# A change to a kernel

A Trainium2 kernel in raw Bass. Each change is traced through the code before it is run; then its result is given, and at the end why.

## The inputs

From the reference program:

~~~python
D_MODEL = 1024
BATCH = 1
SEQ = 512
DEPTH = 2
D_NSA = 512
D_LRU = 512
D_CONV = 512
D_MIX = D_NSA + D_LRU + D_CONV
HEAD_DIM = 64
N_HEADS = D_NSA // HEAD_DIM
N_KV = 2
N_REP = N_HEADS // N_KV
KV_W = N_KV * HEAD_DIM
L_CMP = 32
S_CMP = 16
CMP_HIDDEN = 256
L_SLC = 64
K_SEL = 16
WINDOW = 512
Q_BLOCK = 128
N_BRANCH = 3
ROPE_THETA = 10000.0
LRU_BLOCKS = 8
LRU_BLOCK_W = D_LRU // LRU_BLOCKS
LRU_CONV = 4
LRU_C = 8.0
CONV_K = 31
EPS = 1e-6
NEG = -1e30
FORCE = 1e4
COL_SIZES = (D_NSA, KV_W, KV_W, KV_W, KV_W, KV_W, KV_W, N_HEADS * N_BRANCH,
             D_NSA, D_LRU, D_LRU, D_CONV, D_CONV, D_CONV)
N_IN = D_NSA * 2 + KV_W * 6 + N_HEADS * N_BRANCH + D_LRU * 2 + D_CONV * 3
GRID_W = 64
MEM_LEN = 256
NEG_2 = -1e30
A_HEADS = 8
A_KV_HEADS = 2
B_HEADS = 8
B_KV_HEADS = 2
B_WINDOW = 128
C_HEADS = 8
C_Q_RANK = 256
C_KV_RANK = 128
C_NOPE = 64
C_ROPE = 32
C_V = 64
D_HEADS = 8
D_WIN_R = 8
D_WIN_C = 16
X_HEADS = 4
X_HEAD_DIM = 128
IN_AB = sum(AB_SIZES)
def setup_inputs(seed=0):
    out = dict(first_inputs(seed))
    for name, value in second_inputs(seed + 1).items():
        if name != "x":
            out[name + "_2"] = value
    return out
def setup_inputs(seed=0):
    import zlib
    import numpy as np
    out = dict(_drawn_inputs(seed))
    spreads = {}
    factors = {'norm_g': 3.485,
     'b_gate': 8.0,
     'cmp_pos': 8.0,
     'lru_b_a': 8.0,
     'lru_b_i': 8.0,
     'conv_dw_b': 3.587,
     'conv_ln_g': 6.511,
     'conv_ln_b': 7.163,
     'g_mix_2': 3.475,
     'g_qa_2': 8.0,
     'g_ka_2': 8.0,
     'sink_b_2': 64.0,
     'g_cq_2': 8.0,
     'g_ckv_2': 8.0,
     'rpb_d_2': 6.407,
     'g_xq_2': 7.287,
     'g_mem_2': 4.42}
    for name, (base, spread) in spreads.items():
        noise = np.random.default_rng([zlib.crc32(name.encode()), seed]).standard_normal(out[name].shape)
        drawn = base * np.exp(spread * noise) if base else spread * noise
        out[name] = __import__('jax').numpy.asarray(drawn.astype(out[name].dtype))
    for name, factor in factors.items():
        out[name] = (out[name] * factor).astype(out[name].dtype)
    return out
~~~

## The kernel

This version passes the check below. Parts that the changes do not touch are left out, as marked.

~~~python
from contextlib import ExitStack
import numpy as np
import concourse.bass as bass
from concourse import mybir
F32 = mybir.dt.float32
F32R = mybir.dt.float32r
I32 = mybir.dt.int32
ALU = mybir.AluOpType
ACT = mybir.ActivationFunctionType
AX = mybir.AxisListType
P = 128
T = 512
NT = T // P
D = 1024
DC = D // P
LAYERS = 2
HD = 64
# ... lines 18 to 21 left out
CONV_K = 31
# ... lines 23 to 26 left out
MEM = 256
EPS = 1e-6
# ... lines 29 to 32 left out
RAW_RING = 7
# ... lines 34 to 39 left out
SUMS = 24
# ... lines 41 to 44 left out
class Strip:
    def __init__(self, part, kind, idx, weight, layer, col, chunks, operand, width=P, cols=T, twice=False, stat=None):
        self.part, self.kind, self.idx, self.weight, self.layer = part, kind, idx, weight, layer
        self.col, self.width, self.chunks, self.operand, self.cols = col, width, chunks, operand, cols
        self.twice, self.stat = twice, stat
        self.whole = kind in ("cmp1", "cmp2")
        self.columns = np.arange(col, col + width)
        if kind in HEAD_KINDS:
            first = col - P * idx + HD * idx
            self.columns = np.concatenate([np.arange(first, first + HD), np.arange(first + 4 * HD, first + 5 * HD)])
class Piece:
    def __init__(self, at, k, m, w, strip):
        self.at, self.k, self.m, self.w, self.strip = at, k, m, w, strip
        self.whole = strip.whole
        self.pool = strip.part[0] not in ("A", "B", "PW", "OUT") and not (strip.part[0] in ("XK", "XV") and k)
def plan():
    strips = []
    def add(*a, **k):
        strips.append(Strip(*a, **k))
    for l in range(LAYERS):
        for c in range(4):
            for kind in ("z_lru", "u_lru", "glu_b", "glu_a", "z_conv"):
                add(("A", l), kind, c, "w_in", l, COLS[kind] + P * c, DC, ("h1", l))
# ... lines 68 to 70 left out
        for kind, *i in b:
            if kind == "c":
                add(("B", l), "cmp1", tuple(i), "cmp_w1", (l, i[0]), P * i[1], 16, ("cmp", l, i[0]), cols=2 * N_CMP)
            elif kind == "d":
                add(("B", l), "cmp2", i[0], "cmp_w2", (l, i[0]), 0, 2, ("hid", l, i[0]), width=HD, cols=2 * N_CMP, twice=True)
            else:
                add(("B", l), kind, i[0], "w_in", l, COLS[kind] + P * i[0], DC, ("h1", l))
# ... lines 78 to 84 stand in the diff
                base = 768 * m
                add(("AB", m), "kn" if m == 0 else "kr", 0, "w_in_ab_2", 0, base + 512, DC, ("h2", l))
                for c in range(4):
                    add(("AB", m), "qn" if m == 0 else "qr", c, "w_in_ab_2", 0, base + P * c, DC, ("h2", l))
                add(("AB", m), "v", 0, "w_in_ab_2", 0, base + 640, DC, ("h2", l))
            for c in range(DC):
                add(("OUT2", l), "resid", c, "w_out_ab_2", 0, P * c, DC, ("mix2", l), stat=("h3", l))
        else:
            for c in range(2):
                add(("DN", 0), "cq", c, "w_in_cd_2", 0, P * c, DC, ("h2", l))
            add(("DN", 0), "ckv", 0, "w_in_cd_2", 0, 256, DC, ("h2", l))
            add(("DN", 0), "krope", 0, "w_in_cd_2", 0, 320, DC, ("h2", l), width=96)
            for half in range(2):
                for kind, col in (("qd", 416), ("kd", 928), ("vd", 1440)):
                    for c in range(2):
                        add(("DN", half), kind, c, "w_in_cd_2", 0, col + P * (2 * half + c), DC, ("h2", l))
# ... lines 101 to 104 left out
            for c in range(DC):
                add(("OUT2", l), "resid", c, "w_out_cd_2", 0, P * c, DC, ("mix2", l), stat=("h3", l))
        for c in range(4):
            add(("XK", l), "xk", c, "w_xkv_2", l, P * c, DC, ("mem", l), cols=MEM)
        for c in range(4):
            add(("XV", l), "xv", c, "w_xkv_2", l, 512 + P * c, DC, ("mem", l), cols=MEM)
        for c in range(4):
            add(("XQ", l), "xq", c, "w_xq_2", l, P * c, DC, ("h3", l))
        for c in range(DC):
            add(("XO", l), "resid", c, "w_xo_2", l, P * c, 4, ("mix3", l), stat=("h4", l))
        for half in range(2):
            for j in range(FH):
                f = FH * half + j
                add(("FF", l, half), "gate", j, "w_gate_up_2", l, P * f, DC, ("h4", l))
                add(("FF", l, half), "up", j, "w_gate_up_2", l, FF + P * f, DC, ("h4", l))
            for c in range(DC):
                add(("DOWN", l, half), "resid", c, ("w_down_2", half), l, P * c, FH, ("act", l, half),
                    stat=None if half == 0 else ("h2", l + 1) if l + 1 < LAYERS else ("final", 0))
    at, pieces = 0, []
    for n, s in enumerate(strips):
        s.n, s.pieces = n, []
        s.out = 2 * s.width if s.twice else s.width
        for k in range(0, s.chunks, CUT):
            m = min(CUT, s.chunks - k)
            s.pieces.append(len(pieces))
            pieces.append(Piece(at, k, m, s.out, s))
            at += P * m * s.out
    return strips, pieces, at
def part_range(strips, part):
    ns = [s.n for s in strips if s.part == part]
    return range(ns[0], ns[-1] + 1)
PARAMS = []
for _l in range(LAYERS):
# ... lines 138 to 141 left out
PARAMS += [(("lru_lam", 0), 4), (("lru_lam", 1), 4), (("g_qa", 0), 1), (("g_ka", 0), 1), (("sink", 0), 8), (("g_cq", 0), 2), (("g_ckv", 0), 1),
           (("final_g", 0), 8), (("g_final", 0), 8)]
PARAM_AT = {}
# ... lines 145 to 149 left out
CONSTS = [("ident", P), ("ones", P), ("halves", P), ("rot", P), ("causal", T), ("cmp_mask", NT * CMP_PAD), ("cmp_any", 1), ("inv_freq", 1)]
# ... lines 151 to 160 left out
def build(nc, stream, x_in, mem_in, pos_in, par_in, const_in, extra_in, lruw_in, bias_in, out, counts):
    STRIPS, PIECES, _ = plan()
    new = {}
    first_pass = counts is None
    with ExitStack() as ctx:
        def sb(name, shape, dt=F32):
            return ctx.enter_context(nc.sbuf_tensor(name, shape, dt))
# ... lines 168 to 172 left out
        def mark(topic, key=None, by=1):
            seen = new.setdefault(topic, {})
            seen["#"] = seen.get("#", 0) + by
            assert key is None or key not in seen, (topic, key)
            if key is not None:
                seen[key] = seen["#"]
            return sem(topic), by
        def after(topic, key=None):
            if key is None:
                return sem(topic), new[topic]["#"]
            if first_pass:
                return sem(topic), 1
            return sem(topic), counts[topic][key]
# ... lines 186 to 188 left out
        x_t = sb("x_t", [P, DC, T])
# ... lines 190 to 201 left out
        rstd = sb("rstd", [P, T])
# ... lines 203 to 207 left out
        PAD = CONV_K - 1
        CONV_W = 4 * (PAD + T)
        conv_area = sb("conv_area", [P, CONV_W + 4 * T + T])
        u_conv = conv_area[:, 0:CONV_W].rearrange("p (c t) -> p c t", c=4)
# ... lines 212 to 217 left out
        bank = [ctx.enter_context(nc.psum_tensor(f"bank{i}", [P, T], F32)) for i in range(8)]
# ... lines 219 to 221 left out
        def PR(name, l=0, i=0, w=1):
            a, _ = PARAM_AT[(name, l)]
            return par[:, a + i:a + i + w]
        ident = C("ident")
# ... lines 226 to 248 left out
        def tiles(part):
# ... lines 250 to 276 left out
            elif kind in ("A2", "B2", "C2", "D2"):
                half = part[1]
                heads = range(8) if kind in ("A2", "B2") else range(4)
                for j in range(len(heads) // 2):
                    for i in range(NT):
                        for r in range(2):
# ... lines 283 to 285 left out
                            ks, mask, sink, scale, yc = slice(0, T), None, None, HD ** -0.5, j
# ... lines 287 to 296 left out
                            elif kind == "C2":
                                rows = slice(0, 96)
                                q = qk(side_hi, side_lo, h, rows, qs)
                                v, kchunk, scale, yc = h, 4 + h, 96 ** -0.5, 2 * half + j
# ... lines 301 to 309 left out
            else:
                for pair in range(2):
                    for i in range(NT):
                        for r in range(2):
# ... lines 314 to 317 left out
                            out.append(dict(q=q, k=k, nk=MEM, mask=None, scale=P ** -0.5, sink=None, gate=None,
# ... lines 319 to 324 left out
        mem_t = conv_area[:, 0:DC * MEM].rearrange("p (c t) -> p c t", c=DC)
# ... lines 326 to 330 left out
        sq, sq_sum = [acc[:, 0, :], acc[:, 1, :]], acc[:, 2, :]
        mem_sq, mem_sq_sum = [tmp(0, MEM), tmp(1, MEM)], tmp(2, MEM)
# ... lines 333 to 367 left out
        for s in STRIPS:
            s.units = []
            for u in rope_units(s):
                s.units.append(len(UNITS))
                UNITS.append(u)
        PROGRAM = [("tables",)]
# ... lines 374 to 380 stand in the diff
                            ("attend", ("A2", 0)), ("tables2", "1d"), ("strips", ("AB", 1)), ("end",),
                            ("attend", ("B2", 0))]
            else:
                PROGRAM += [("norm", ("h2", l), "g_mix", l), ("tables2", "c")]
                for half in range(2):
                    PROGRAM += ([("bias", 1)] if half else []) + [("strips", ("DN", half)), ("end",), ("attend", ("D2", half))]
                for half in range(2):
                    PROGRAM += [("strips", ("C", half)), ("end",)]
                    if half == 1:
                        PROGRAM += [("mem", l)]
                    PROGRAM += [("attend", ("C2", half))]
            PROGRAM += [("split", ("mix2", l), (7,)), ("strips", ("OUT2", l)), ("strips", ("XK", l)), ("strips", ("XV", l)),
                        ("norm", ("h3", l), "g_xq", l), ("strips", ("XQ", l)), ("end",), ("attend", ("X2", l)),
                        ("split", ("mix3", l), (2, 3)), ("strips", ("XO", l)), ("norm", ("h4", l), "g_ffn", l)]
            for half in range(2):
                PROGRAM += [("strips", ("FF", l, half)), ("strips", ("DOWN", l, half))]
        PROGRAM += [("final",)]
        FACTOR = {}
        for l in range(LAYERS):
            FACTOR.update({("A", l): ("h1", l), ("AB", 0) if l == 0 else ("DN", 0): ("h2", l), ("XK", l): ("mem", l),
                           ("XQ", l): ("h3", l), ("FF", l, 0): ("h4", l)})
        SOURCE = {}
        for s in STRIPS:
            if s.stat is not None:
                SOURCE.setdefault(s.stat, {})[s.idx] = s.n
        LAST_USE = {("h2", 0): part_range(STRIPS, ("OUT", 1))[-1], ("h1", 1): part_range(STRIPS, ("OUT", 0))[-1],
                    ("h2", 1): part_range(STRIPS, ("FF", 0, 1))[-1]}
        for l in range(LAYERS):
            LAST_USE[("h3", l)] = part_range(STRIPS, ("OUT2", l))[-1]
            LAST_USE[("h4", l)] = part_range(STRIPS, ("XO", l))[-1]
        DEFER = {PROGRAM[i][1] for i in range(len(PROGRAM) - 1) if PROGRAM[i][0] == "strips" and PROGRAM[i + 1][0] == "norm"
                 and PROGRAM[i][1][0] in ("OUT", "XO", "DOWN")}
        BEFORE_ATTENTION = {PROGRAM[i][1] for i in range(len(PROGRAM) - 1) if PROGRAM[i][0] == "strips" and PROGRAM[i + 1][0] == "end"
                            and PROGRAM[i][1][0] != "PW"}
        FOLLOWS = {}
        for i, step in enumerate(PROGRAM):
            if step[0] == "attend":
                FOLLOWS[step[1]] = next(part_range(STRIPS, st[1])[0] for st in PROGRAM[i:] if st[0] == "strips")
# ... lines 419 to 422 left out
        for step in PROGRAM:
            if step[0] == "attend":
                ts = tiles(step[1])
                family = {"NSA": ("mix", step[1][1]), "X2": ("mix3", step[1][1]), "A2": ("mix2", 0), "B2": ("mix2", 0)}.get(step[1][0], ("mix2", 1))
                for t in ts:
                    t["a"], t["g"] = at_tile, at_group
                    t["first"], t["last"] = t["pos"] == 0, t["pos"] == t["size"] - 1
                    at_tile += 1
                    at_group += t["last"]
# ... lines 432 to 435 left out
        for i, step in enumerate(PROGRAM):
            if step[0] == "end":
                PROGRAM[i] = ("end", ENDS)
# ... lines 439 to 453 left out
        def mixed_chunk(name, k):
            if name[0] == "mix":
                return (4, 0, 8)[k // 4] + k % 4
            return (k + 4) % 8 if name == ("mix2", 1) else k
        def extras(part):
            ex = {}
            def at(i, *stage):
                ex.setdefault(i, []).append(stage)
            kind = part[0]
            if kind == "NSA":
                l = part[1]
                at(8, "ln_sum", l)
                at(10, "ln_mean", l)
                at(12, "ln_spread", l)
                for c in range(4):
                    at(14 + c, "ln_centre", l, c)
                    at(44 + c, "ln_scale", l, c)
                    at(96 + c // 2, "ln_silu", l, c)
                    at(98 + c // 2, "ln_split", l, c)
                    at(66 + c, "split", ("mix", l), c)
                at(35, "ln_var", l)
                at(37, "ln_factor", l)
                at(41, "ln_spread_factor", l)
                for j in range(3):
                    at(24 * (j + 1) + 10, "split", ("mix", l), 4 + j)
            elif kind == "B2":
                for k in range(4):
                    at(4 + k, "split", ("mix2", 0), k)
                for j in range(3):
                    at(8 * (j + 1) + 8, "split", ("mix2", 0), 4 + j)
            elif part == ("C2", 1):
                for k in range(6):
                    at(2 + k, "split", ("mix2", 1), k)
                at(16, "split", ("mix2", 1), 6)
            elif kind == "X2":
                for k in range(2):
                    at(16 + k, "split", ("mix3", part[1]), k)
# ... lines 491 to 500 stand in the diff
                return vraw[0], (0, 1)
            if s.kind == "v_w":
                return vraw[1], (2, 3)
            if s.kind == "vd":
                return vraw[s.idx], (2 * s.idx, 2 * s.idx + 1)
            if s.kind == "ukv":
# ... lines 507 to 524 left out
        def sums(t):
            at = 136 + t["size"] * (t["g"] % (SUMS // t["size"]))
            return small[:, at:at + t["size"]], small[:, at + SUMS:at + SUMS + t["size"]]
        def MX(a):
            return col(40 + a % E_RING)
        def score_bank(t):
            return bank[1 + t["a"] % SCORE_BANKS][:, 0:t["nk"]]
# ... lines 532 to 542 left out
        def stages(n, rng, *after_strip):
            for i, stage in enumerate(after_strip):
                if n - 1 - i >= rng[0]:
                    stage(n - 1 - i)
        def flush(rng, *after_strip):
            for n in range(rng[-1] + 1, rng[-1] + 1 + len(after_strip)):
                for i, stage in enumerate(after_strip):
                    if rng[0] <= n - 1 - i <= rng[-1]:
# ... lines 551 to 553 left out
        def _(sp):
            sp.dma_start(par[:, :], par_in).then_inc(*mark("par_in", 0, 16))
            def load(p):
                q = PIECES[p]
                at, m, w = q.at, q.m, q.w
                if p >= RAW_RING:
                    last = p - RAW_RING
                    sp.wait_ge(*after("weights_used" if PIECES[last].whole else split_topic(last), last))
                sp.dma_start(w_raw[:, p % RAW_RING, 0:m * w], stream[at:at + P * m * w].rearrange("(p f) -> p f", p=P)
# ... lines 563 to 565 left out
            for c in range(DC):
                sp.dma_start(x_t[:, c, :], x_in[P * c:P * c + P, :]).then_inc(*mark(f"x_in{c}", c, 16))
# ... lines 568 to 573 left out
            for c in range(DC):
# ... lines 575 to 578 left out
        def _(pe):
# ... lines 580 to 582 left out
                return pe.matmul(dst, w[1], m[0], start=False, stop=stop)
            def factor_sum(name):
                _, total, nt, at, _, _, _ = sums_of(name)
                if name == ("h1", 0):
                    pe.wait_ge(*after("const_in", 0))
                pe.wait_ge(*after("squares_added", (name, DC - 1)))
# ... lines 589 to 600 stand in the diff
                    pe.wait_ge(*after("strip_taken", n - 2))
                dst = bank[n % 2][0:s.out, 0:s.cols]
                for p in s.pieces:
                    k0, m, w = PIECES[p].k, PIECES[p].m, PIECES[p].w
                    if s.whole:
                        pe.wait_ge(*after(f"weights_in{p % RAW_RING}", p))
                    else:
                        pe.wait_ge(*after(split_topic(p), p))
                    for k in range(k0, k0 + m):
                        if between is not None and k == s.chunks // 2:
                            between()
# ... lines 612 to 624 left out
            def side(n):
# ... lines 626 to 630 left out
                if s.n in TURNS:
# ... lines 632 to 635 left out
                    for b in range(s.cols // P):
                        ins = pe.transpose(bank[4 + s.turn % 2][:, P * b:P * b + P], src[:, P * b:P * b + P], ident)
                    ins.then_inc(*mark("v_turned", s.turn))
                if s.kind == "cmp2" and s.idx == 1:
                    pe.wait_ge(*after("strip_taken", n))
                    for g in range(2):
                        ins = pe.transpose(bank[6][0:N_CMP, HD * g:HD * g + HD], vcr[0:HD, N_CMP * g:N_CMP * g + N_CMP], ident[0:HD, 0:HD])
                    ins.then_inc(*mark("vc_turned", s.layer[0]))
                if s.kind == "u_lru":
# ... lines 645 to 650 left out
                    pe.matmul(bank[4][:, :], lruw[:, c, :], xc, start=True, stop=True)
                    pe.matmul(bank[5][:, :], lruw[:, 4 + c, :], xc, start=True, stop=True).then_inc(*mark("lru_mm", (l, c)))
                if s.kind == "g":
                    l = s.layer
                    pe.wait_ge(*after("gates_sig", l))
                    for i in range(NT):
                        ins = pe.transpose(bank[6][:, 24 * i:24 * i + 24], gsb[:, P * i:P * i + P], ident[0:24, 0:24])
# ... lines 658 to 697 left out
            def attend(part):
                ts, between = ATT[part], extras(part)
# ... lines 700 to 704 left out
                def turn(t):
# ... lines 706 to 709 left out
                    for b, (_, rows) in enumerate(t["pv"]):
                        ins = pe.transpose(bank[4 + a % 2][0:rows, P * b:P * b + P], E[a % E_RING][:, P * b:P * b + rows], ident)
                    ins.then_inc(*mark("probs_turned", a))
                def values(t):
                    a, g, w, r = t["a"], t["g"], t["width"], 2 * t["pos"] // t["size"]
                    pe.wait_ge(*after("probs_copied", a))
                    if t["first"] and g >= 2:
                        pe.wait_ge(*after("outputs_taken", g - 2))
                    dst = bank[6 + g % 2][HD * r:HD * r + HD, 0:P] if w == HD else bank[6 + g % 2][:, P * r:P * r + P]
# ... lines 719 to 723 left out
                for i in range(len(ts) + VALUE_LAG + 1):
# ... lines 725 to 730 left out
                    for stage in between.get(i, ()):
                        extra_stage(*stage)
            def extra_stage(kind, l, c=None):
                if kind in ("ln_sum", "ln_var"):
                    pe.wait_ge(*after("ln_added" if kind == "ln_sum" else "ln_squares", l))
                    for i in range(NT):
                        ins = pe.matmul(bank[0][:, i:i + 1], u_conv[:, 0, PAD + P * i:PAD + P * i + P], C("ones")[:, 0:1], start=True, stop=True)
                    ins.then_inc(*mark(kind, l))
                elif kind in ("ln_spread", "ln_spread_factor"):
                    pe.wait_ge(*after("ln_mean" if kind == "ln_spread" else "ln_factor", l))
                    f = LN_MEAN if kind == "ln_spread" else LN_R
                    for i in range(NT):
                        ins = pe.matmul(bank[0][:, P * i:P * i + P], f[:, i:i + 1].to_broadcast([P, P]), ident, start=True, stop=True)
# ... lines 744 to 746 left out
            def pe_end(k):
                pe.drain().then_inc(*mark("part_ended_pe", ("P", k)))
                pe.wait_ge(*after("part_ended_act", ("A", k)))
                pe.wait_ge(*after("part_ended", ("D", k)))
            seen = set()
            for step in PROGRAM:
                kind = step[0]
                if kind == "strips":
                    rng = part_range(STRIPS, step[1])
                    name = FACTOR.get(step[1])
                    for n in rng:
                        between = None
                        if name is not None and n < rng[0] + 2:
                            between = lambda: (factor_sum, factor_spread)[n - rng[0]](name)
                            if name not in SOURCE:
                                between = None if n == rng[0] else (lambda: factor_sum(name))
                        strip(n, STRIPS[n].operand not in seen, between)
                        if name is not None and n == rng[0] + 1 and name not in SOURCE:
                            factor_spread(name)
                        seen.add(STRIPS[n].operand)
                        stages(n, rng, side, late, later)
                    flush(rng, side, late, later)
                elif kind == "attend":
# ... lines 770 to 779 stand in the diff
            def split_to(p_end):
                while state["split"] <= min(p_end, len(PIECES) - 1):
                    p = state["split"]
                    state["split"] += 1
                    if PIECES[p].whole:
                        continue
                    m, w, j = PIECES[p].m, PIECES[p].w, SLOT_OF[p]
# ... lines 787 to 789 left out
                    act.activation(w_hi[:, j, 0:m * w], w_raw[:, p % RAW_RING, 0:m * w], ACT.Copy
                                   ).then_inc(*mark("weights_high", p))
            def high(name, k, src, scale=1.0):
                act.activation(operand(name, k)[0], src, ACT.Copy, scale=scale).then_inc(*mark("operand_high", (name, k)))
            def square(name, c, src):
                buf, total, nt, _, _, _, _ = sums_of(name)
                if c >= 3:
                    act.wait_ge(*after("squares_added", (name, c - 2)))
                act.activation(total if c == 0 else buf[c % 2], src, ACT.Square).then_inc(*mark("squares", (name, c)))
            def norm(name, g, l, last):
# ... lines 800 to 819 stand in the diff
            def factor_copy(name):
                _, _, nt, _, _, _, _ = sums_of(name)
                act.wait_ge(*after("factor_spread", name))
                act.activation(mstd if name[0] == "mem" else rstd[:, :], bank[7][:, 0:P * nt], ACT.Copy).then_inc(*mark("factor_in", name))
            def evac(n):
                s = STRIPS[n]
                k = s.kind
# ... lines 827 to 833 left out
                elif k == "g":
                    act.wait_ge(*after("strip_taken", n))
                    act.activation(gsb, gsb, ACT.Sigmoid, bias=PR("b_gate", s.layer)[0:24, :]).then_inc(*mark("gates_sig", s.layer))
# ... lines 837 to 841 left out
                elif k == "cmp1":
                    kv, c = s.idx
                    act.wait_ge(*after("strip_taken", n))
                    act.activation(hid[:, c, :], hid[:, c, :], ACT.Silu).then_inc(*mark("cmp_silu", (s.layer, c)))
                elif k == "pw2":
                    act.wait_ge(*after("strip_taken", n))
# ... lines 848 to 853 stand in the diff
                        if c == 0:
                            act.wait_ge(*after("mem_in", l))
                        high(("mem", l), c, mem_t[:, c, :], PR("g_mem", l, c))
                        square(("mem", l), c, mem_t[:, c, :])
                elif k == "cmp2" and s.idx == 0:
                    act.wait_ge(*after("strip_taken", n))
                    act.activation(kc_hi[:, :, 0:N_CMP], kcr.rearrange("p (g n) -> p g n", g=2), ACT.Copy
                                   ).then_inc(*mark("kc_high", s.layer[0]))
                elif k in ("qd", "kd", "xq", "xk"):
                    act.wait_ge(*after("strip_taken", n))
                    hi, _ = direct(s)
                    act.activation(hi, raw[n % 2][:, 0:s.cols], ACT.Copy).then_inc(*mark("direct_high", n))
                elif k == "ukv":
                    act.wait_ge(*after("strip_taken", n))
                    i = s.idx
                    act.activation(side_hi[0:HD, 4 + i, :], vraw4[0:HD, i, :], ACT.Copy)
                    act.activation(side_hi[HD:96, 4 + i, :], krb[HD:96, :], ACT.Copy).then_inc(*mark("direct_high", n))
# ... lines 871 to 876 left out
            def side(n):
# ... lines 878 to 884 left out
                if s.kind == "u_lru":
                    l, c = s.layer, s.idx
                    act.wait_ge(*after("lru_mm", (l, c)))
                    act.activation(lr, bank[4][:, :], ACT.Sigmoid, bias=PR("lru_b_a", l, c)).then_inc(*mark("lru_r", (l, c)))
                    act.activation(li, bank[5][:, :], ACT.Sigmoid, bias=PR("lru_b_i", l, c)).then_inc(*mark("lru_gates", (l, c)))
                    act.wait_ge(*after("lru_r", (l, c)))
                    act.wait_ge(*after("decay", 0))
                    act.activation(la, lr, ACT.Exp, scale=sp8n[:, 4 * l + c:4 * l + c + 1]).then_inc(*mark("lru_a", (l, c)))
                    act.activation(lr, lr, ACT.Tanh, scale=sp8[:, 4 * l + c:4 * l + c + 1]).then_inc(*mark("lru_th", (l, c)))
            def roped(n):
                s = STRIPS[n]
                for u in s.units:
                    dst = UNITS[u][1]
                    if isinstance(dst, int):
                        rows = 96 if s.kind == "uq" else P
                        act.wait_ge(*after("roped", u))
                        act.activation(side_hi[0:rows, dst, :], rr[0:rows, :], ACT.Copy).then_inc(*mark("roped_high", u))
# ... lines 902 to 914 left out
            def attend(part):
                ts, between = ATT[part], extras(part)
                def exps(t):
# ... lines 918 to 921 left out
                    total, sinks = sums(t)
                    p = t["pos"]
                    act.activation(e, e, ACT.Exp, bias=m, scale=-1.0, accum_out=total[:, p:p + 1]).then_inc(*mark("exps", a))
                    if t["sink"] is not None:
                        act.activation(sinks[:, p:p + 1], t["sink"], ACT.Exp, bias=m).then_inc(*mark("sinks", a))
                def copy(t):
# ... lines 928 to 932 left out
                    act.activation(PT[a % PT_RING][0:rows, 0:n], bank[4 + a % 2][0:rows, 0:n], ACT.Copy).then_inc(*mark("probs_copied", a))
# ... lines 934 to 966 left out
            def act_end(k):
                act.drain().then_inc(*mark("part_ended_act", ("A", k)))
                act.wait_ge(*after("part_ended_pe", ("P", k)))
                act.wait_ge(*after("part_ended", ("D", k)))
            act.wait_ge(*after("par_in", 0))
            for at, step in enumerate(PROGRAM):
                kind = step[0]
                if kind == "tables":
                    act.wait_ge(*after("lam_abs", 0))
                    act.activation(small[:, 8:16], small[:, 0:8], ACT.Exp, scale=-1.0).then_inc(*mark("lam_exp", 0))
                    split_to(last_of(0))
                elif kind == "norm":
                    l = step[3]
                    if step[1][0] == "h1":
                        act.dma_start(lruw, lruw_in[l].rearrange("c p m -> p c m")).then_inc(*mark("lruw_in", l, 16))
                    norm(step[1], step[2], l, PROGRAM[at - 1][1] if PROGRAM[at - 1][0] == "strips" else None)
# ... lines 983 to 995 left out
                elif kind == "mem":
                    l = step[1]
                    act.dma_start(mem_t, mem_in.rearrange("(c p) t -> p c t", p=P)).then_inc(*mark("mem_in", l, 16))
                elif kind == "strips":
                    rng = part_range(STRIPS, step[1])
                    most = last_of(rng[-1]) if step[1] in BEFORE_ATTENTION else len(PIECES)
                    for n in rng:
                        split_to(min(last_of(n + 1), most))
                        if n == rng[0] and step[1] in FACTOR:
                            factor_root(FACTOR[step[1]])
                            split_to(last_of(n + 2))
                            factor_copy(FACTOR[step[1]])
                            if step[1] == ("DN", 0):
                                load_bias(0)
                        if step[1] in DEFER and n == rng[-1]:
                            break
                        evac(n)
                        split_to(min(last_of(n + 2), last_of(n) + SPLIT_RING, most))
                        stages(n, rng, side, late, later)
                        if step[1] == ("A", 0) and n == rng[0] + 6:
                            sines()
                    else:
                        flush(rng, side, late, later)
                elif kind == "attend":
                    attend(step[1])
                elif kind == "split":
                    for k in step[2]:
# ... lines 1023 to 1031 stand in the diff
            def settle(ins):
                ins.then_inc(*mark("dve_step"))
                dve.wait_ge(*after("dve_step"))
            def split_to(p_end):
                while state["split"] <= min(p_end, len(PIECES) - 1):
                    p = state["split"]
                    state["split"] += 1
# ... lines 1039 to 1052 left out
            def add_squares(name, c):
                buf, total, _, _, _, _, _ = sums_of(name)
                if c:
                    if c == 1:
                        dve.wait_ge(*after("squares", (name, 0)))
                    dve.wait_ge(*after("squares", (name, c)))
                    dve.tensor_tensor(total, total, buf[c % 2], ALU.add).then_inc(*mark("squares_added", (name, c)))
                    dve.wait_ge(*after("squares_added", (name, c)))
            def norm(name, g, l, last):
                for c in range(DC):
                    low(name, c, x_t[:, c, :], PR(g, l, c))
                if name not in SOURCE:
                    split_to(last_of(first_strip(name) + 1))
                    for c in range(DC):
                        add_squares(name, c)
                if last in DEFER:
                    for n in part_range(STRIPS, last)[-2:]:
# ... lines 1070 to 1083 stand in the diff
                return dve.tensor_tensor(dst, bank[n % 2][0:rows, 0:s.cols], f[0:rows, 0:s.cols], ALU.mult)
            def evac(n):
                s = STRIPS[n]
                k = s.kind
                dve.wait_ge(*after("weights_used", last_of(n)))
                src = bank[n % 2]
                if k in ("z_lru", "z_conv", "z_nsa"):
                    c = s.idx + {"z_nsa": 0, "z_lru": 4, "z_conv": 8}[k]
                    scaled(n, ybuf[:, c, :]).then_inc(*mark("strip_taken", n))
                elif k == "u_lru":
# ... lines 1094 to 1096 left out
                    w = lambda j: PR("lru_conv_w", l, 4 * c + j)
                    settle(dve.tensor_scalar(xc, u_lru[:, 0:T], w(0), PR("lru_conv_b", l, c), ALU.mult, ALU.add))
# ... lines 1099 to 1105 left out
                elif k == "glu_a":
                    l, c = s.layer, s.idx
                    u = u_conv[:, c, PAD:]
# ... lines 1109 to 1144 left out
                elif k == "resid":
                    dve.tensor_tensor(x_t[:, s.idx, :], src[:, :], x_t[:, s.idx, :], ALU.add).then_inc(*mark("strip_taken", n))
# ... lines 1147 to 1171 left out
            def head_factor(n):
                w, size, v, r, t = head_sums(n)
                dve.wait_ge(*after("head_sum", n))
                dve.tensor_scalar(v, bank[2][:, 0:NT * w], 1.0 / size, EPS, ALU.mult, ALU.add).then_inc(*mark("head_mean", n))
# ... lines 1176 to 1181 left out
            def head_norm(n):
                s = STRIPS[n]
                dve.wait_ge(*after("head_spread", n))
                if s.kind in ("qn", "kn"):
                    g, v = PR("g_qa" if s.kind == "qn" else "g_ka"), HN(n)
                    dve.scalar_tensor_tensor(out=v, in0=v, scalar=g, in1=bank[6][:, :], op0=ALU.mult, op1=ALU.mult).then_inc(*mark("head_normed", n))
                    dve.wait_ge(*after("head_normed", n))
                else:
                    for c in range(2 if s.kind == "cq" else 1):
                        g = PR("g_cq", 0, c) if s.kind == "cq" else PR("g_ckv")
                        v = LAT(s.kind, c)
                        dve.scalar_tensor_tensor(out=v, in0=v, scalar=g, in1=bank[6][:, :], op0=ALU.mult, op1=ALU.mult).then_inc(*mark("lat_in", (s.kind, c)))
# ... lines 1194 to 1197 left out
            def side(n):
                s = STRIPS[n]
                if ends_norm(s):
                    head_factor(n)
                if s.kind not in ("qn", "kn"):
                    rope(n)
                if s.kind == "cmp1" and s.idx == (0, 1):
# ... lines 1205 to 1210 stand in the diff
                        name = ("mem", s.part[1])
                        low(name, s.idx, mem_t[:, s.idx, :], PR("g_mem", s.part[1], s.idx))
                        add_squares(name, s.idx)
                if n in TURNS:
                    i, heads = s.turn, turn_src(s)[1]
                    dve.wait_ge(*after("v_turned", i))
                    src = bank[4 + i % 2]
# ... lines 1218 to 1225 left out
                if s.kind in ("qd", "kd"):
                    dve.wait_ge(*after("bias_in", s.part[1]))
                    b = bias_t[:, s.idx + (2 if s.kind == "kd" else 0), :, :]
                    m = extra("colmask").unsqueeze(1).to_broadcast([P, 15, GRID])
                    settle(dve.scalar_tensor_tensor(out=b, in0=b, scalar=float(HD) ** 0.5, in1=m, op0=ALU.mult, op1=ALU.add))
                if s.kind == "cmp2" and s.idx == 1:
                    dve.wait_ge(*after("vc_turned", s.layer[0]))
                    settle(dve.tensor_copy(vcz[0:N_CMP, :, :], bank[6][0:N_CMP, 0:P].rearrange("p (g d) -> p g d", g=2)))
                if s.kind == "g":
                    l = s.layer
                    dve.wait_ge(*after("gates_turned", l))
                    settle(dve.tensor_copy(gates[:, :, :].rearrange("p i g -> p (i g)"), bank[6][:, 0:NT * 24]))
                    g0 = gates[:, 0, :].rearrange("p (h b) -> p h b", b=3)[:, :, 0]
                    dve.tensor_scalar(g0, g0, C("cmp_any"), None, ALU.mult)
            def rope(n):
                s = STRIPS[n]
                for u in s.units:
# ... lines 1243 to 1246 left out
                    table = {("AB", 0): "2d", ("AB", 1): "1d", ("DN", 0): "c"}.get(s.part)
# ... lines 1248 to 1251 left out
                    settle(dve.tensor_tensor(rt[0:rows, :], bank[3][0:rows, :], sin_t[0:rows, :], ALU.mult))
# ... lines 1253 to 1294 left out
            def attend(part):
                ts, between = ATT[part], extras(part)
# ... lines 1297 to 1305 left out
                        ins = dve.tensor_scalar(e, x, -t["scale"], None, ALU.mult, ALU.min, accum_out=MX(a))
# ... lines 1307 to 1311 left out
                def normed(t):
                    a = t["a"]
                    total, sinks = (x[:, t["pos"]:t["pos"] + 1] for x in sums(t))
# ... lines 1315 to 1346 left out
            def extra_stage(kind, l, c=None):
                if kind == "split":
                    low(l, c, mixed(l, c))
                elif kind == "ln_mean":
                    dve.wait_ge(*after("ln_sum", l))
                    dve.tensor_scalar(LN_MEAN, bank[0][:, 0:NT], 1.0 / 512, None, ALU.mult).then_inc(*mark("ln_mean", l))
                elif kind == "ln_centre":
                    dve.wait_ge(*after("ln_spread", l))
                    dve.tensor_tensor(acc[:, c, :], acc[:, c, :], bank[0][:, :], ALU.subtract).then_inc(*mark("ln_centred", (l, c)))
                elif kind == "ln_factor":
                    dve.wait_ge(*after("ln_var", l))
                    dve.tensor_scalar(LN_V, bank[0][:, 0:NT], 1.0 / 512, EPS, ALU.mult, ALU.add).then_inc(*mark("ln_mean_square", l))
# ... lines 1359 to 1364 left out
                elif kind == "ln_scale":
                    dve.wait_ge(*after("ln_spread_factor", l))
                    dve.tensor_tensor(acc[:, c, :], acc[:, c, :], bank[0][:, :], ALU.mult).then_inc(*mark("ln_scaled", (l, c)))
                elif kind == "ln_split":
                    low(("un", l), c, acc[:, c, :])
            def dve_end(k):
                dve.drain().then_inc(*mark("part_ended", ("D", k)))
# ... lines 1372 to 1414 left out
            def decay():
                dve.wait_ge(*after("par_in", 0))
                lam = PR("lru_lam", 0, 0, 8)
# ... lines 1418 to 1428 left out
            dve.memset(u_conv[:, :, 0:PAD], 0.0)
            for at, step in enumerate(PROGRAM):
# ... lines 1431 to 1434 left out
                elif kind == "norm":
                    l = step[3]
                    norm(step[1], step[2], l, PROGRAM[at - 1][1] if PROGRAM[at - 1][0] == "strips" else None)
                    if step[1][0] == "h1":
# ... lines 1439 to 1444 left out
                elif kind == "strips":
                    rng = part_range(STRIPS, step[1])
                    most = last_of(rng[-1]) if step[1] in BEFORE_ATTENTION else len(PIECES)
                    for n in rng:
                        split_to(min(last_of(n + 1), most))
                        if n == rng[0] and step[1] in FACTOR:
                            factor(FACTOR[step[1]])
                            split_to(last_of(n + 2))
                            dve.wait_ge(*after("factor_in", FACTOR[step[1]]))
                        evac(n)
                        if step[1] in DEFER and n == rng[-1]:
                            break
                        split_to(min(last_of(n + 2), last_of(n) + SPLIT_RING, most))
                        stages(n, rng, side, late, later)
# ... lines 1459 to 1464 stand in the diff
                    attend(step[1])
                elif kind == "split":
                    for k in step[2]:
# ... lines 1468 to 1479 stand in the diff
                    for c in range(DC):
                        dve.scalar_tensor_tensor(out=ybuf[:, c, :], in0=x_t[:, c, :], scalar=PR("g_final", 0, c), in1=rstd[:, :],
                                                 op0=ALU.mult, op1=ALU.mult).then_inc(*mark("y_out", c))
        @block.gpsimd
        def _(pool):
            def settle(ins):
                ins.then_inc(*mark("pool_step"))
                pool.wait_ge(*after("pool_step"))
# ... lines 1488 to 1496 left out
            for l in range(LAYERS):
                for c in range(2):
                    pool.wait_ge(*after("glu", (l, c)))
                    w = lambda j: PR("dw_w", l, CONV_K * c + j)
                    a = acc[:, c, :]
                    pool.tensor_scalar(a, u_conv[:, c, 0:T], w(0), PR("dw_b", l, c), ALU.mult, ALU.add).then_inc(*mark("tap_done"))
                    for j in range(1, CONV_K):
                        pool.wait_ge(*after("tap_done"))
                        pool.tensor_scalar(tap, u_conv[:, c, j:j + T], w(j), None, ALU.mult).then_inc(*mark("tap_done"))
# ... lines 1506 to 1510 left out
                s = [u_conv[:, c, PAD:] for c in range(4)]
# ... lines 1512 to 1529 left out
def shape_constants():
# ... lines 1531 to 1538 left out
    named = dict(
        ident=np.eye(P, dtype=f), ones=np.ones((P, P), f), halves=(d[:, None] // HD == d[None, :] // HD).astype(f),
# ... lines 1541 to 1586 left out
def pack_params(a):
# ... lines 1588 to 1590 left out
    def put(name, l, v):
        at, w = PARAM_AT[(name, l)]
# ... lines 1593 to 1649 left out
~~~

## The check

Each version is built for the chip and then run in the instruction-level simulator with its race detector on. The run must end, and the outputs must be finite and agree with the reference within bounds. A version can fail by a data race, a semaphore race, a deadlock, NaN or inf, wrong values, a read of memory that it has not written, or a refusal by the build. The simulator fills memory that was never written with NaN and refuses most reads of bytes that still belong to an earlier tile.

## Change 1, to the kernel above

~~~diff
--- before.py
+++ after.py
@@ -78,7 +78,7 @@
         for c in range(4):
             add(("PW", l), "pw2", c, "conv_w_pw2", l, P * c, 4, ("un", l))
         for c in range(DC):
-            add(("OUT", l), "resid", c, "w_out", l, P * c, 12, ("mix", l), stat=("h1", l + 1) if l + 1 < LAYERS else ("first", 0))
+            add(("OUT", l), "resid", c, "w_out", l, P * c, 12, ("mix", l), stat=("h1", l + 1) if l + 1 < LAYERS else ("h2", 0))
     for l in range(LAYERS):
         if l == 0:
             for m in range(2):
@@ -374,7 +374,6 @@
         for l in range(LAYERS):
             PROGRAM += [("norm", ("h1", l), "norm_g", l), ("strips", ("A", l)), ("strips", ("B", l)), ("end",),
                         ("attend", ("NSA", l)), ("split", ("mix", l), (7,)), ("strips", ("PW", l)), ("strips", ("OUT", l))]
-        PROGRAM += [("between",)]
         for l in range(LAYERS):
             if l == 0:
                 PROGRAM += [("norm", ("h2", l), "g_mix", l), ("tables2", "2d"), ("strips", ("AB", 0)), ("end",), ("mem", l),
@@ -491,10 +490,14 @@
             return ex
         LN_MEAN, LN_V, LN_R, LN_T = small[:, 76:80], small[:, 64:68], small[:, 68:72], small[:, 72:76]
         def sums_of(name):
-            m = name[0] == "mem"
-            a = 64 + 12 * m
+            m, f = name[0] == "mem", name[0] == "first"
+            a = 64 + 12 * (m or f)
             n = (MEM if m else T) // P
-            return (mem_sq if m else sq, mem_sq_sum if m else sq_sum, n, 4 * m,
+            if f:
+                buf, total = [u_conv[:, 0, PAD:], u_conv[:, 1, PAD:]], u_conv[:, 2, PAD:]
+            else:
+                buf, total = (mem_sq, mem_sq_sum) if m else (sq, sq_sum)
+            return (buf, total, n, 4 * (m or f),
                     small[:, a:a + n], small[:, a + 4:a + 4 + n], small[:, a + 8:a + 8 + n])
         def turn_src(s):
             if s.kind == "v_s" or s.kind == "v":
@@ -589,12 +592,19 @@
                 for i in range(nt):
                     ins = pe.matmul(bank[7][:, at + i:at + i + 1], total[:, P * i:P * i + P], C("ones")[:, 0:1], start=True, stop=True)
                 ins.then_inc(*mark("token_sums", name))
+                if name == ("h2", 0):
+                    factor_sum(("first", 0))
             def factor_spread(name):
                 _, _, nt, _, _, r, _ = sums_of(name)
                 pe.wait_ge(*after("factor", name))
                 for i in range(nt):
                     ins = pe.matmul(bank[7][:, P * i:P * i + P], r[:, i:i + 1].to_broadcast([P, P]), ident, start=True, stop=True)
                 ins.then_inc(*mark("factor_spread", name))
+                if name == ("h2", 0):
+                    r = sums_of(("first", 0))[5]
+                    for i in range(nt):
+                        ins = pe.matmul(bank[5][:, P * i:P * i + P], r[:, i:i + 1].to_broadcast([P, P]), ident, start=True, stop=True)
+                    ins.then_inc(*mark("first_spread", 0))
             def strip(n, fresh, between=None):
                 s = STRIPS[n]
                 if n >= 2:
@@ -770,10 +780,9 @@
                     attend(step[1])
                 elif kind == "end":
                     pe_end(step[1])
-                elif kind in ("between", "final"):
-                    name = ("first" if kind == "between" else "final", 0)
-                    factor_sum(name)
-                    factor_spread(name)
+                elif kind == "final":
+                    factor_sum(("final", 0))
+                    factor_spread(("final", 0))
         @block.scalar
         def _(act):
             state = {"split": 0}
@@ -800,20 +809,22 @@
                 if name in LAST_USE:
                     act.wait_ge(*after("weights_used", last_of(LAST_USE[name])))
                 for c in range(DC):
+                    if c == DC - 1 and last in DEFER:
+                        evac(part_range(STRIPS, last)[-1])
                     if name == ("h1", 0):
                         act.wait_ge(*after(f"x_in{c}", c))
                     elif name == ("h2", 0):
-                        act.wait_ge(*after("x_normed", c))
+                        act.wait_ge(*after("x_gained", c))
                     else:
                         act.wait_ge(*after("strip_taken", SOURCE[name][c]))
-                    if c == DC - 1 and last in DEFER:
-                        evac(part_range(STRIPS, last)[-1])
                     high(name, c, x_t[:, c, :], PR(g, l, c))
                 if name not in SOURCE:
                     split_to(last_of(first_strip(name) + 1))
                     for c in range(DC):
                         square(name, c, x_t[:, c, :])
             def factor_root(name):
+                if name == ("h2", 0):
+                    factor_root(("first", 0))
                 _, _, _, _, v, r, _ = sums_of(name)
                 act.wait_ge(*after("mean_square", name))
                 act.activation(r, v, ACT.Sqrt).then_inc(*mark("norm_root", name))
@@ -848,6 +859,12 @@
                     high(("mix", s.layer), 8 + s.idx, mixed(("mix", s.layer), 8 + s.idx))
                 elif k == "resid" and s.stat is not None:
                     act.wait_ge(*after("strip_taken", n))
+                    if s.stat == ("h2", 0):
+                        x = x_t[:, s.idx, :]
+                        square(("first", 0), s.idx, x)
+                        act.wait_ge(*after("squares", (("first", 0), s.idx)))
+                        act.activation(x, x, ACT.Copy, scale=PR("final_g", 0, s.idx)).then_inc(*mark("x_gained", s.idx))
+                        act.wait_ge(*after("x_gained", s.idx))
                     square(s.stat, s.idx, x_t[:, s.idx, :])
                     if s.part[0] == "OUT2":
                         l, c = s.part[1], s.idx
@@ -1023,9 +1040,9 @@
                         split(step[1], k)
                 elif kind == "end":
                     act_end(step[1])
-                elif kind in ("between", "final"):
-                    factor_root(("first" if kind == "between" else "final", 0))
-                    factor_copy(("first" if kind == "between" else "final", 0))
+                elif kind == "final":
+                    factor_root(("final", 0))
+                    factor_copy(("final", 0))
         @block.vector
         def _(dve):
             state = {"split": 0}
@@ -1070,14 +1087,27 @@
                         side(n)
             def factor(name):
                 _, _, nt, at, v, r, t = sums_of(name)
+                r1 = sums_of(("first", 0))[5]
+                if name == ("h2", 0):
+                    factor(("first", 0))
+                    dve.wait_ge(*after("factor", ("first", 0)))
                 dve.wait_ge(*after("token_sums", name))
-                dve.tensor_scalar(v, bank[7][:, at:at + nt], 1.0 / D, EPS, ALU.mult, ALU.add).then_inc(*mark("mean_square", name))
+                if name == ("h2", 0):
+                    settle(dve.tensor_tensor(t, r1, r1, ALU.mult))
+                    settle(dve.tensor_tensor(t, t, bank[7][:, at:at + nt], ALU.mult))
+                    dve.tensor_scalar(v, t, 1.0 / D, EPS, ALU.mult, ALU.add).then_inc(*mark("mean_square", name))
+                else:
+                    dve.tensor_scalar(v, bank[7][:, at:at + nt], 1.0 / D, EPS, ALU.mult, ALU.add).then_inc(*mark("mean_square", name))
                 dve.wait_ge(*after("norm_root", name))
                 settle(dve.reciprocal(r, r))
                 settle(dve.tensor_tensor(t, r, r, ALU.mult))
                 settle(dve.tensor_tensor(t, t, v, ALU.mult))
                 settle(dve.tensor_scalar(t, t, -0.5, 1.5, ALU.mult, ALU.add))
-                dve.tensor_tensor(r, r, t, ALU.mult).then_inc(*mark("factor", name))
+                if name == ("h2", 0):
+                    settle(dve.tensor_tensor(r, r, t, ALU.mult))
+                    dve.tensor_tensor(r, r, r1, ALU.mult).then_inc(*mark("factor", name))
+                else:
+                    dve.tensor_tensor(r, r, t, ALU.mult).then_inc(*mark("factor", name))
             def scaled(n, dst, rows=P, factor=None):
                 s = STRIPS[n]
                 f = rstd if factor is None else factor
@@ -1205,6 +1235,8 @@
                     cmp_blocks(s.layer[0], 1)
                 if s.kind == "pw2":
                     low(("mix", s.layer), 8 + s.idx, mixed(("mix", s.layer), 8 + s.idx))
+                if s.kind == "resid" and s.stat == ("h2", 0):
+                    add_squares(("first", 0), s.idx)
                 if s.kind == "resid" and s.stat is not None:
                     add_squares(s.stat, s.idx)
                     if s.part[0] == "OUT2":
@@ -1459,6 +1491,10 @@
                         if step[1] == ("A", 0) and n == rng[0] + 6:
                             tables()
                         taps(step[1], n - rng[0])
+                        if step[1] == ("AB", 0) and 1 <= n - rng[0] < 5:
+                            dve.wait_ge(*after("first_spread", 0))
+                            for c in (2 * (n - rng[0]) - 2, 2 * (n - rng[0]) - 1):
+                                settle(dve.tensor_tensor(x_t[:, c, :], x_t[:, c, :], bank[5][:, :], ALU.mult))
                     else:
                         flush(rng, side, late, later)
                 elif kind == "attend":
@@ -1468,12 +1504,6 @@
                         low(step[1], k, mixed(step[1], k))
                 elif kind == "end":
                     dve_end(step[1])
-                elif kind == "between":
-                    factor(("first", 0))
-                    dve.wait_ge(*after("factor_in", ("first", 0)))
-                    for c in range(DC):
-                        dve.scalar_tensor_tensor(out=x_t[:, c, :], in0=x_t[:, c, :], scalar=PR("final_g", 0, c), in1=rstd[:, :],
-                                                 op0=ALU.mult, op1=ALU.mult).then_inc(*mark("x_normed", c))
                 elif kind == "final":
                     factor(("final", 0))
                     dve.wait_ge(*after("factor_in", ("final", 0)))
~~~

### Trace

1. The diff in order.
   - `plan`: the OUT strips of layer 1 take `stat=("h2", 0)` instead of `("first", 0)`.
   - PROGRAM: `("between",)` is removed, so `("strips", ("OUT", 1))` is followed directly by `("norm", ("h2", 0), ...)`.
   - `sums_of`: "first" gets buffers `u_conv[:, 0..1, PAD:]`, total `u_conv[:, 2, PAD:]`, bank 7 columns 4:8 and `small` 76:88.
   - PE: `factor_sum` and `factor_spread` of h2,0 also handle "first", and bank 5 receives the broadcast of r1 (`first_spread`).
   - ACT: `norm` moves the deferred `evac` up and waits on `x_gained`, `factor_root` recurses, and the resid evac adds a square, an in-place gain and `x_gained`.
   - DVE: `factor` combines both norms, `side` adds both squares, AB 0 scales `x_t` from bank 5, and the between block goes.

2. What does the removed step release? The DVE block waited on `factor_in` of first and marked `x_normed`; ACT's only printed wait on `x_normed` becomes `x_gained`. `x_gained` is marked by ACT alone, once for each of eight keys, and the keys 0..7 all exist in both passes. ("first", 0) leaves SOURCE and ("h2", 0) enters it with eight entries. So AB 0 now uses `between` on both of its first strips: strip 0 calls `factor_sum`, strip 1 calls `factor_spread`. The lambda is called inside `strip(n, ...)`, so n holds the current strip.

3. DEFER now contains ("OUT", 1). DVE breaks after `evac` of chunk 7 and before its stages. By then `side` has run for chunks 0..5: stage n runs `side(n-1)`, and at chunk 6 it ran chunk 5. `norm` then runs `low` for all chunks and `side` for `[-2:]`, chunks 6 and 7. ACT breaks before `evac` of chunk 7 and runs it inside `norm` at c = 7. Does the moved evac matter? At c = 7 the wait for `x_gained` 7 needs the mark that this evac makes; with the wait in front ACT would block itself. The evac comes first. For other names evac itself waits `strip_taken`, so the order there is harmless. For h1,0 the previous step is `("tables",)`, so `last` is None.

4. Square rings. For chunk c ≥ 3, `square` waits `squares_added` (name, c-2), for both names.
   - Chunk 0: both squares go straight into their totals; `add_squares` does nothing.
   - Chunk 1: both use `buf[1]`. DVE waits squares 0 and 1, then adds.
   - Chunk 3: ACT waits for chunk 1's add, made by DVE at `side` of chunk 1, in the stages of chunk 2 and so before DVE's evac of chunk 3.
   - Chunk 7: ACT waits for chunk 5's adds, already issued before the break in step 3. DVE's first `low` calls do not stand in the way.
   
   ACT makes marks in the order first,c then h2,c, and DVE adds in that order. Each topic keeps one incrementing engine, so no count can be met by another engine's increments.

5. In-place gain on ACT: `square(("first", 0), ...)`, a wait on its `squares`, then `activation(x, x, ACT.Copy, scale=PR("final_g", ...))`, a wait on `x_gained`, then the h2 square. Both same-engine dependencies have a completion wait. The DVE write of `x_t` is closed by `strip_taken`. A per-partition scale with Copy is the form `high` already uses, and the Trainium skill's ScalarE page gives pointer scales as legal. FP32 SBUF operands raise no alignment issue.

6. Are the `u_conv` bytes free during OUT 1? Layer 1's squares in `u_conv[:, 0, PAD:]` are read by PE at `ln_var`, tile 35. From there PE feeds `ln_factor`, `ln_spread_factor` and `ln_scaled`, and the LN chain goes on to `ln_silu` at tile 96. Probability copies on ACT from later tiles follow PE instructions after `ln_var`. OUT 1 is later still, and ACT waits `strip_taken` there. The reads of total by PE come at AB 0 strip 0. `mem_t` covers `conv_area` 0:2048 and would overwrite it, but ("mem", 0) stands after AB 0 and its `("end",)`, where `act_end` waits for PE and DVE. `("tables2", "2d")` runs between the writes and the PE read; its buffers are left out, so whether it touches `conv_area` is undecided and no fault can be claimed from it.

7. Small slots and bank 7. "first" takes v = 76:80, r = 80:84, t = 84:88; h2 takes 64:68, 68:72, 72:76. They are disjoint. `LN_MEAN` at 76:80 is finished with, and mem's factor comes at XK. PE writes bank 7 columns 0:4 for h2, then 4:8 for first. DVE starts with `factor(("first", 0))`, waiting the later token sum, so PE has finished both groups before any DVE read of the bank. PE next writes bank 7 in `factor_spread` after `factor` of h2, which follows DVE's last read. No bank overlap arises.

8. Could the roots lock? ACT runs `factor_root(first)`, then h2. DVE makes `mean_square` of first, waits its root, finishes `factor` of first, and only then makes h2's `mean_square`. The orders agree. PE's strip 1 waits for `factor` of h2 at k = 4; ACT's part of its weight split was issued by `split_to(last_of(n + 1))` before `factor_root`. ACT then waits `factor_spread`, issued in that strip. No cycle.

9. Arithmetic. With y = x·g, the first result is y·r1. Its mean square is r1²·sum(y²)/D, and the code computes exactly t = r1², t·bank 7, then /D + EPS. The final factor is r·r1, applied to projections of unscaled y·g_mix. Each dependent DVE operation is settled or waited. The AB 1 strips use the same h2 operand and `rstd`, so they agree too.

10. Bank 5. PE writes 4×128 columns, all 512, one 2 KiB bank. Prior NSA probabilities there were waited by PE through `probs_copied`. In AB 0 the printed norm and rope reads use banks 2, 6 and 3. AB 0 has strips kn, four qn, v: offsets 0..5. DVE scales chunks 0,1 at offset 1; 2,3 at offset 2; 4,5 at offset 3; 6,7 at offset 4; so all eight once. The V transpose may use bank 4 or 5, but its source is produced by DVE's evac at offset 5, after the settled last multiply. `first_spread` arises in strip 1, which does not depend on DVE passing that wait.

11. Do earlier readers of `x_t` finish before scaling? ACT's `high` feeds DVE's `low`, and ACT's h2 squares are waited by `add_squares`; DVE's own reads precede settled operations. How `low` waits on `high` is left out, though AB 0's PE work consumes both operands. The next use is OUT2's resid add, long after.

12. Forecast: the riskiest new access is the "first" total in `u_conv` until AB 0, followed by `mem_t` in the same bytes; the `("end",)` barrier closes the latter. No printed line yields a race, a cycle or a wrong factor. The remaining doubt lies in the omitted table buffers, and a pass is expected.

Verdict before the run: it passes the check (chance of passing: 83 in 100).

### Result

The version passed the check.

## Why change 1 passed

A near version deadlocked:

~~~text
DeadlockException: Deadlock detected!
simulate(): machine quiescent with 54 timeline(s) still parked — deadlock:
  core 0 I-17151: parked on SemWait { wait: SyncWait { sync_type: semaphore, id: 162, ant_name: Some("s_x_gained"), wait_mode: sem_ge_imm, wait_value: Some(8), wait_reg: None }, receive_overhead_ns: 4 }
  core 0 I-23008: parked on SemWait { wait: SyncWait { sync_type: semaphore, id: 141, ant_name: Some("s_operand_high"), wait_mode: sem_ge_imm, wait_value: Some(56), wait_reg: None }, receive_overhead_ns: 7 }
[cut]
~~~

From that version to this one:

~~~diff
--- before.py
+++ after.py
@@ -810,4 +810,6 @@
                     act.wait_ge(*after("weights_used", last_of(LAST_USE[name])))
                 for c in range(DC):
+                    if c == DC - 1 and last in DEFER:
+                        evac(part_range(STRIPS, last)[-1])
                     if name == ("h1", 0):
                         act.wait_ge(*after(f"x_in{c}", c))
@@ -816,6 +818,4 @@
                     else:
                         act.wait_ge(*after("strip_taken", SOURCE[name][c]))
-                    if c == DC - 1 and last in DEFER:
-                        evac(part_range(STRIPS, last)[-1])
                     high(name, c, x_t[:, c, :], PR(g, l, c))
                 if name not in SOURCE:
~~~

The easiest place to break is the order inside ACT's `norm` loop for the last chunk. `("OUT", 1)` is now followed by a norm, so it is in `DEFER`: its strip loop breaks before the last `evac`, and `norm` runs that evac at c = 7. The same iteration waits `after("x_gained", c)`, and the only mark of key 7 stands inside that evac. An in-order engine cannot pass a wait whose increment it issues itself later; that rule follows from the code, and the message confirms it.

The passing version calls `evac(part_range(STRIPS, last)[-1])` before the wait. The near version called it after. Its message shows `s_x_gained` parked for value 8, the eighth mark, which is key 7. The `s_operand_high` wait for 56 is likely DVE's `low` of the same chunk, starved because ACT never reaches `high`; the message does not name the engine.

In the kernel before the change the late evac did no harm: other names wait on `strip_taken`, which DVE marks, and DVE runs its last evac before its own break. The wait on `x_normed` was likewise fed by DVE. The hazard came with moving the mark onto ACT itself. Chip behaviour: not run.

The trace in hindsight. The forecast was right. Step 3 decided it: "With the wait in front ACT would block itself" is exactly the near version's deadlock, and it was closed with the moved evac. Step 12 ranks the `u_conv` total as the riskiest new access, while the near run puts the sharpest edge at the wait on `x_gained`. Steps 6 and 11 rested partly on left-out lines: the buffers of `tables2` and how `low` waits on `high`. The pass shows no simulator fault from either, though it does not show those lines.

To carry over. When a wait's increment is moved to the engine that waits, check that in that engine's own program order the instruction carrying the increment comes first, especially for a last iteration deferred out of its loop.
